# A change to a kernel

A Trainium2 kernel in raw Bass for eight cores. Each change is traced through the code before it is run; then its result is given, and at the end why.

## The inputs

From the reference program:

~~~python
D_MODEL = 1024
BATCH = 4
SEQ = 4096
DEPTH = 1
ATTN_HEADS = 4
ATTN_HEAD_DIM = 64
ATTN_WIDTH = ATTN_HEADS * 2 * ATTN_HEAD_DIM
CONV_WIDTH = D_MODEL // 2
CONV_K = 3
Q_BLOCK = 128
NORM_EPS = 1e-6
LAMBDA_PARAM_STD = 0.1
IN_SPLITS = (
    ATTN_WIDTH,
    ATTN_WIDTH,
    ATTN_WIDTH,
    ATTN_WIDTH,
    CONV_WIDTH,
    CONV_WIDTH,
    CONV_WIDTH,
    CONV_WIDTH,
    D_MODEL,
    D_MODEL,
)
IN_COLS = sum(IN_SPLITS)
kernel_name = "hybrid_diffattn_shortconv_gated_merge"
def setup_inputs(seed: int = 0) -> dict:
    key = jax.random.key(seed)
    ks = jax.random.split(key, 16)
    f32 = jnp.float32
    nrm = lambda k, shape, s: jax.random.normal(k, shape, f32) * s
    return {
        "x": nrm(ks[0], (BATCH, SEQ, D_MODEL), 1.0),
        "w_in": nrm(ks[1], (DEPTH, D_MODEL, IN_COLS), D_MODEL ** -0.5),
        "lambda_q1": nrm(ks[2], (DEPTH, ATTN_HEAD_DIM), LAMBDA_PARAM_STD),
        "lambda_k1": nrm(ks[3], (DEPTH, ATTN_HEAD_DIM), LAMBDA_PARAM_STD),
        "lambda_q2": nrm(ks[4], (DEPTH, ATTN_HEAD_DIM), LAMBDA_PARAM_STD),
        "lambda_k2": nrm(ks[5], (DEPTH, ATTN_HEAD_DIM), LAMBDA_PARAM_STD),
        "subln_gain": 1.0 + nrm(ks[6], (DEPTH, 2 * ATTN_HEAD_DIM), 0.02),
        "conv_w": nrm(ks[7], (DEPTH, CONV_K, CONV_WIDTH), CONV_K ** -0.5),
        "w_attn_o": nrm(ks[8], (DEPTH, ATTN_WIDTH, D_MODEL), ATTN_WIDTH ** -0.5),
        "w_conv_o": nrm(ks[9], (DEPTH, CONV_WIDTH, D_MODEL), CONV_WIDTH ** -0.5),
        "b_merge": nrm(ks[10], (DEPTH, 2 * D_MODEL), 0.01),
        "w_out": nrm(ks[11], (DEPTH, D_MODEL, D_MODEL), D_MODEL ** -0.5),
        "g_pre": 1.0 + nrm(ks[12], (DEPTH, D_MODEL), 0.02),
        "g_post": 1.0 + nrm(ks[13], (DEPTH, D_MODEL), 0.02),
    }
~~~

## The kernel

This version passes the check below. Parts that the changes do not touch are left out, as marked.

~~~python
import contextlib
import math
import ml_dtypes
import numpy as np
import concourse.bass as bass
import concourse.mybir as mybir
from concourse.bass_utils import run_bass_kernel_spmd
F32 = mybir.dt.float32
BF16 = mybir.dt.bfloat16
AF = mybir.ActivationFunctionType
ALU = mybir.AluOpType
D = 1024
KC = 8
# ... lines 14 to 16 left out
EPS = 1e-6
LAM_INIT = 0.8 - 0.6 * math.exp(-0.3 * 0)
SLOPES = [2.0 ** (-8.0 * (i + 1) / 4) for i in range(4)]
NPT = 4
NZ = 2
NR = 6
NX = 10
# ... lines 24 to 30 stand in the diff
BACKLOG = 3.5
AHEAD_MAX = 0.5
# ... lines 33 to 39 stand in the diff
BLOCKS.append((2, 0))
NBLK = len(BLOCKS)
# ... lines 42 to 57 stand in the diff
    def diag(dl, place=None):
        return [(4 * s + dl, [(qb, qb if place is None else place) for qb in range(dl, 4)], True)]
    ds = [diag(1) + diag(3, 0), diag(2), diag(0)]
    if s == 0:
        return [ds[2], ds[0], ds[1]]
    gu = []
    for k in range(4):
# ... lines 65 to 67 left out
S_ORDER = [3, 0, 2, 1]
UNITS = []
# ... lines 70 to 73 left out
NG = len(GROUPS)
PIECES = [(n, kds) for n in range(NU) for kds in PIECE_KDS]
PIECES_OF = [[p for p, (n, _) in enumerate(PIECES) if n == u] for u in range(NU)]
MASKED = [n for n in range(NU) if any(dg for _, _, dg in UNITS[n][3])]
def ncols(n):
    return sum(len(cols) for _, cols, _ in UNITS[n][3])
def exp_calls(p):
    n, kds = PIECES[p]
    _, s, h, segs, _, _ = UNITS[n]
    at = {}
    for j, cols, _ in segs:
        for qb, cb in cols:
            at[cb] = float(SLOPES[h] * 256.0 * (j - (4 * s + qb if h == 0 else 4 * s + 1.5)))
# ... lines 87 to 95 left out
def av_list(n, kds, masked):
    _, s, h, segs, first, _ = UNITS[n]
    order = []
    for j, cols, dg in segs:
        for k, (qb, cb) in enumerate(cols):
            if (dg and k == 0) == masked:
                order += [(kd, m, qb, cb, j) for kd in kds for m in range(2)]
    if first:
        order.sort(key=lambda x: (2 if x[1] == 0 else 0) + (x[2] == 3) * (1 if x[1] else -1))
# ... lines 105 to 135 stand in the diff
MERGE_W = 20
SIDE_STEPS = {"kq": 8, "z": 8, "tr": 1, "halo": 2, "cc": 8, "cx": 8, "cb": 8, "zc": 8}
SIDE_MM = {"kq": 0.2155, "z": 0.228, "tr": 0.24, "halo": 0.22, "cc": 0.2155, "cx": 0.2155, "cb": 0.2155, "zc": 0.2155}
NSIDE = len(KQ_LATE) + NG + NG - 1 + 4 + 4 * 16
def deal():
    order = {"pe": [], "act": [], "dve": [], "pool": []}
    clock = {"pe": 0.0, "act": 0.0, "dve": 0.0, "pool": 0.0}
    lag = {"pe": 0.22, "act": 0.13, "dve": 0.13, "pool": 0.15}
    end = {}
    def did(eng, item, cost):
        order[eng].append(item)
        clock[eng] += cost
        end[item] = clock[eng] + lag[eng]
    def when(*items):
        t = 0.0
        for it in items:
            if it not in end:
                return None
            t = max(t, end[it])
        return t
# ... lines 156 to 163 left out
    nx = {"qk": 0, "av": 0, "exp": 0, "z": 0, "tr": 0, "mask": 0, "comb": 0, "w": 0, "conv": 0}
# ... lines 165 to 209 left out
    while True:
# ... lines 211 to 213 left out
        eng = min(clock, key=lambda k: (clock[k], k))
        now = clock[eng]
        cands = []
        if eng == "pe":
            p = nx["qk"]
            if p < len(PIECES):
# ... lines 220 to 227 left out
                _, s, h, segs, first, last = UNITS[n]
# ... lines 229 to 257 left out
            if order["pe"] and order["pe"][-1][0] == "qk" and order["pe"][-1][1] == PIECES_OF[PIECES[order["pe"][-1][1]][0]][0]:
                cands = [c for c in cands if c[2] and c[2][0] == "qk"]
            ready = [c for c in cands if c[0] <= now and c[2]]
# ... lines 261 to 265 left out
            if ready:
                def rank(c):
                    kind = c[2][0]
# ... lines 269 to 309 left out
            else:
# ... lines 311 to 323 left out
                cost = SIDE_MM[x[0]]
# ... lines 325 to 377 left out
        if eng == "dve":
            for item in vec:
# ... lines 380 to 421 left out
                elif kind == "gate":
# ... lines 423 to 426 left out
                    cost, rank = 0.36, 3.5
                elif kind == "zgain":
                    t = when(("z_in", item[1]))
                    cost, rank = 0.68, 4
                elif kind == "tap":
                    q, k = item[1], item[2]
                    need = [("cx_in", q)]
# ... lines 434 to 439 left out
                    cost, rank = (0.49 if k == 2 else 0.75), (1.5 if ("cb", q // 4, q % 4) in sides else TAP_RANK)
                elif kind == "cgate":
                    t = when(("zc_in", item[1]))
                    cost, rank = 0.7, 5
# ... lines 444 to 448 left out
            cands = [c for c in cands if c[2] == heads[c[2][0]]]
            ready = [c for c in cands if c[0] <= now]
# ... lines 451 to 455 left out
            item, cost = ready[0][2:]
            vec.remove(item)
            did("dve", item, cost)
            kind = item[0]
# ... lines 460 to 491 left out
        for item in pool_q:
            if item[0] == "halo_in":
                need, cost = [("cx_in", item[1])], 0.4
                if item[1] >= 2:
                    need.append(("tap", item[1] - 2, 0))
            elif item[0] == "rs":
                need, cost = [("ms", item[1])], 1.25
            else:
                need, cost = [], 0.6
# ... lines 501 to 503 left out
        ready = [c for c in cands if c[0] <= now]
# ... lines 505 to 508 left out
        item, cost = ready[0][1:]
# ... lines 510 to 516 left out
class Once:
    def __init__(self, engine):
        self.engine = engine
        self.seen = {}
    def wait_ge(self, sem, value):
        if self.seen.get(id(sem), 0) < value:
            self.seen[id(sem)] = value
            self.engine.wait_ge(sem, value)
def build_program():
    nc = bass.Bass("TRN2", target_bir_lowering=False)
    def din(name, shape, dt=F32):
        return nc.dram_tensor(name, list(shape), dt, kind="ExternalInput").ap()
# ... lines 529 to 546 left out
    order, SIDES, SIDE_BANK = deal()
# ... lines 548 to 552 left out
    for item in order["pe"]:
        if item[0] in ("av", "avm"):
# ... lines 555 to 565 left out
    with contextlib.ExitStack() as st:
        K = 1024
        ARENA_BYTES = 212736
        arena = st.enter_context(nc.sbuf_tensor("arena", [128, ARENA_BYTES // 2], BF16))
        psum = st.enter_context(nc.psum_tensor("psum", [128, 8, 512], F32))
        def reg(off, nbytes, dt):
            assert off + nbytes <= ARENA_BYTES, (off, nbytes)
            a = arena[:, off // 2:(off + nbytes) // 2]
            return a.bitcast(F32) if dt == F32 else a
# ... lines 575 to 607 left out
        V = reg(v_off, 33280, BF16).rearrange("p (j h e) -> p j h e", j=32, h=4)
        kt_off = take(32 * K)
        KT = [reg(kt_off + h * 8 * K, 8 * K, BF16) for h in range(4)]
# ... lines 611 to 620 left out
        PT = [reg(a, 4 * K, BF16).rearrange("p (a q) -> p a q", a=4) for a in (pt_off, pt_off + 4 * K, pt_off + 8 * K, spare_off)[:NPT]]
        late_ring = [take(2 * K), take(2 * K)]
        r0 = o
        take(20 * K)
        hTp = [reg(take(8 * K), 8 * K, BF16).rearrange("p (a b) -> p a b", a=KC) for _ in range(2)]
        wk = [reg(take(2 * K), 2 * K, BF16).rearrange("p (a b) -> p a b", a=KC) for _ in range(4)]
        wq = [reg(take(2 * K), 2 * K, BF16).rearrange("p (a b) -> p a b", a=KC) for _ in range(2)]
        wv = [reg(take(2 * K), 2 * K, BF16).rearrange("p (a b) -> p a b", a=2) for _ in range(4)]
# ... lines 629 to 635 stand in the diff
        lam_t = reg(r0 + 19 * K + 512, 512, F32)
        onesf = reg(r0 + 19 * K, 512, F32)
        assert o <= ARENA_BYTES, o
        o = r0
        ring = [reg(a, 2 * K, BF16).rearrange("p (a b) -> p a b", a=KC) for a in [take(2 * K) for _ in range(4)] + late_ring]
        wz_off = take(8 * K)
        wz = reg(wz_off, 8 * K, BF16).rearrange("p (a b) -> p a b", a=KC)
# ... lines 643 to 647 left out
        prod = [reg(take(2112), 2080, F32).rearrange("p (b n) -> p b n", b=4) for _ in range(2)]
        ut = [reg(take(2 * K), 2 * K, F32).rearrange("p (b n) -> p b n", b=4) for _ in range(2)]
        tt = [reg(take(2 * K), 2 * K, F32) for _ in range(2)]
        zr = [reg(take(2 * K), 2 * K, F32) for _ in range(2)]
        tt += [reg(take(2 * K), 2 * K, F32) for _ in range(2)]
        assert o <= ARENA_BYTES, o
        yT = reg(kt_off, 32 * K, BF16).rearrange("p (j t) -> p j t", j=KC)
# ... lines 655 to 661 left out
        S_S1 = small[:, 4:5]
        S_S2 = small[:, 5:6]
        S_E1 = small[:, 6:7]
        S_E2 = small[:, 7:8]
        S_NLAM = small[:, 8:9]
# ... lines 667 to 678 left out
        d_x = [sem(f"x_landed{b}") for b in range(NX)]
        d_gcol = sem("gain_landed")
        d_fsc = sem("fsc_landed")
        d_wv = [sem(f"wv_landed{q}") for q in range(4)]
# ... lines 683 to 697 left out
        s_sum = sem("square_sums")
        s_hi = sem("sums_rounded")
        s_lo = sem("sums_rest")
        s_sqmm = sem("sums_spread")
# ... lines 702 to 709 left out
        s_lamsum = sem("lambda_sums")
        s_lamexp = sem("lambda_exps")
        s_lam = sem("lambda_set")
# ... lines 713 to 764 left out
        def kq_dst(what, kd, t, h):
            if what == "k":
                c0 = (kd * 4 + t) * 512
# ... lines 768 to 779 left out
        def sync_program(engine):
            sp = Once(engine)
            def x_load(n):
                if n >= NX:
                    sp.wait_ge(s_normed, normed(n - NX))
                w = KC * tokens_of(n)
                engine.dma_start(out=xr[:, n % NX, :, :].rearrange("p a b -> p (a b)")[:, 0:w], in_=x_source(n)).then_inc(d_x[n % NX], 16)
# ... lines 787 to 791 left out
            sp.wait_ge(d_wv[0], 16)
            x_load(3)
            sp.wait_ge(d_wv[2], 16)
# ... lines 795 to 827 left out
        def tensor_program(engine):
            pe = Once(engine)
            def sums_of_block(n):
                pe.wait_ge(s_onesf, 1)
                pe.wait_ge(s_square, n + 1)
                if n >= 2:
                    pe.wait_ge(s_root, n - 1)
                for kc in range(KC):
                    mm = engine.matmul(bank(n % 2)[:, 0:128], lhsT=onesf, rhs=squares[n % 2][:, kc * 128:(kc + 1) * 128],
                                       start=(kc == 0), stop=(kc == KC - 1))
                mm.then_inc(s_sqmm, 1)
            def sums_spread(k):
                w = sum(tokens_of(n) for n in STAT[k])
                pe.wait_ge(s_onesb, 1)
                pe.wait_ge(s_hi, k - FULL + 1)
                pe.wait_ge(s_lo, k - FULL + 1)
                if k >= 2:
                    pe.wait_ge(s_root, k - 1)
                engine.matmul(bank(k % 2)[:, 0:w], lhsT=onesb, rhs=sum_hi[k % 2][:, 0:w], start=True, stop=False)
                engine.matmul(bank(k % 2)[:, 0:w], lhsT=onesb, rhs=sum_lo[k % 2][:, 0:w], start=False, stop=True).then_inc(s_sqmm, 1)
            def block_ready(n):
                pe.wait_ge(s_normed, normed(n))
            def value_bank(n):
                return 2 + n if n < FIRST else 2 + n % 2
            def values(n, steps=range(KC)):
                kd, i = BLOCKS[n]
                block_ready(n)
                if n >= FIRST:
                    pe.wait_ge(s_v, n - 1)
                for kc in steps:
                    pe.wait_ge(d_wv[kc // 2], 16)
                    h = hTo[:, kc, i * 128:(i + 1) * 128] if kd == 0 else hTp[(i // 4) % 2][:, kc, (i % 4) * 128:(i % 4 + 1) * 128]
                    mm = engine.matmul(bank(value_bank(n)), lhsT=h, rhs=wv[kc // 2][:, kc % 2, :], start=(kc == 0), stop=(kc == KC - 1))
                if kc == KC - 1:
                    mm.then_inc(s_vmm, 1)
            def kq_step(what, kd, t, h, bk, kc):
                if (what, h) in KQ_RING and (what, kd, t, h) in KQ_LATE:
                    w = ring[KQ_RING[what, h]]
                else:
# ... lines 867 to 891 stand in the diff
                        pe.wait_ge(s_kq, tile - 3)
                    pe.wait_ge((d_wk if what == "k" else d_wq)[h], 16)
                    for b in range(8 * t + 4 * kd, 8 * t + 4 * kd + 4):
                        block_ready(b)
                    for kc in range(KC):
                        mm = kq_step(what, kd, t, h, 4 + tile % 4, kc)
                    mm.then_inc(s_kqmm, 1)
                    tile += 1
            for n in range(NBLK):
                block_ready(n)
            pe.wait_ge(s_v, 2 * NB)
            pe.wait_ge(s_kq, len(KQ_EARLY))
            def scores(p):
                n, kds = PIECES[p]
                _, s, h, segs, _, _ = UNITS[n]
                for what, kd, t, hh in KQ_LATE:
                    if hh == h and (what == "k" or t == s):
                        pe.wait_ge(s_out, side_at["kq", what, kd, t, hh] + 1)
                for kd in kds:
# ... lines 911 to 915 left out
                    for j, cols, _ in segs:
                        kcol = (kd * 16 + j) * 128
                        q0, c0, w = cols[0][0], cols[0][1], len(cols)
                        for m in range(2):
                            mm = engine.matmul(psum[:, 2 * kd + m, c0 * 128:(c0 + w) * 128], lhsT=KT[h][64 * m:64 * m + 64, kcol:kcol + 128],
                                               rhs=QT[h][64 * m:64 * m + 64, s * 512 + q0 * 128:s * 512 + (q0 + w) * 128],
                                               start=True, stop=True, skip_group_check=True)
                mm.then_inc(s_score, 1)
            opened = {}
            def products(n, kds, masked):
# ... lines 926 to 930 left out
                for kd, m, qb, cb, j in av_list(n, kds, masked):
# ... lines 932 to 937 left out
                    mm = engine.matmul(acc, lhsT=PT[n % NPT][:, 2 * kd + m, cb * 128:(cb + 1) * 128], rhs=V[:, kd * 16 + j, h, :],
                                       start=(opened.get(bk) != g), stop=last, skip_group_check=True)
                    opened[bk] = g
                mm.then_inc(s_av, 1)
            def side_step(i, k):
# ... lines 943 to 950 left out
                if x[0] == "kq":
                    if (x[1], x[4]) in KQ_RING:
                        pe.wait_ge(d_ring[KQ_RING[x[1], x[4]]], 16)
                    mm = kq_step(*x[1:], bk, k)
                elif x[0] == "z":
# ... lines 956 to 958 left out
                    for kc in range(4 * (k % 2), 4 * (k % 2) + 4):
                        i0 = (4 * s + qb) * 128
                        mm = engine.matmul(bank(bk)[:, qb * 128:(qb + 1) * 128], lhsT=hTo[:, kc, i0:i0 + 128], rhs=wz[:, kc, h * 128:(h + 1) * 128],
                                           start=(qb == 0 and kc == 0), stop=(kc == KC - 1), skip_group_check=True)
                elif x[0] == "tr":
# ... lines 964 to 966 left out
                    for qb in range(4):
                        mm = engine.transpose(bank_bf16(bk)[:, qb * 128:(qb + 1) * 128], gat[g % 2][:, qb, :], identb)
                elif x[0] == "halo":
                    w = CONV_W + 4 * x[1] + k
                    pe.wait_ge(d_ring[w % NR], ring_landed(w))
                    for kc in range(KC):
                        mm = engine.matmul(bank(bk)[:, 32 * k:32 * k + 32], lhsT=ring[w % NR][:, kc, :], rhs=hTh[:, kc, :],
                                           start=(k == 0 and kc == 0), stop=(kc == KC - 1), skip_group_check=True)
                else:
# ... lines 976 to 978 left out
                    mm = engine.matmul(bank(bk), lhsT=ring[w % NR][:, k, :], rhs=hTo[:, k, S_ORDER[t] * 512:(S_ORDER[t] + 1) * 512],
                                       start=(k == 0), stop=(k == KC - 1))
                if k == SIDE_STEPS[x[0]] - 1:
                    mm.then_inc(s_full, 1)
# ... lines 983 to 997 left out
            for m in range(NM):
# ... lines 999 to 1006 left out
                for br in range(2):
                    if m == LAST_TURN and br == 1:
                        pe.wait_ge(s_gate, 4 * NG)
                        pe.wait_ge(s_mprod, 2 * (m - 2) + 2)
                        for qb in range(4):
                            mm = engine.transpose(bank_bf16(b0 + 3)[:, qb * 128:(qb + 1) * 128], gat[(NG - 1) % 2][:, qb, :], identb)
                        mm.then_inc(s_lastturn, 1)
# ... lines 1014 to 1016 left out
                    for kc in range(KC):
                        mm = engine.matmul(bank(b0 + br), lhsT=ring[(w + br) % NR][:, kc, :], rhs=hTo[:, kc, t * 512:(t + 1) * 512],
                                           start=(kc == 0), stop=(kc == KC - 1))
                    mm.then_inc(s_gatemm, 1)
                pe.wait_ge(d_ring[(w + 2) % NR], ring_landed(w + 2))
                for br, half in ((0, gattnT), (1, gconvT)):
# ... lines 1023 to 1034 left out
                    for c in range(4):
                        mm = engine.matmul(bank(b0 + 2 + br), lhsT=ring[(w + 2) % NR][:, 4 * br + c, :], rhs=half[:, c, t * 512:(t + 1) * 512],
                                           start=(c == 0), stop=(c == 3))
                    mm.then_inc(s_branch, 1)
            pe.wait_ge(d_wo, 16)
            for n in range(NB):
# ... lines 1041 to 1048 left out
                for half in range(2):
                    for j in range(KC):
                        mm = engine.matmul(bank(b0 + half), lhsT=yT[:, j, i * 128:(i + 1) * 128], rhs=wo[:, j, half * 512:(half + 1) * 512],
                                           start=(j == 0), stop=(j == KC - 1))
                    mm.then_inc(s_omm, 1)
        def scalar_program(engine):
            act = Once(engine)
            def square(n):
                if n >= NBLK:
                    return
                w = KC * tokens_of(n)
                act.wait_ge(d_x[n % NX], x_landed(n))
                if n >= 2:
                    wait_sums(act, n - 2)
                engine.activation(out=squares[n % 2][:, 0:w], in_=xr[:, n % NX, :, :].rearrange("p a b -> p (a b)")[:, 0:w],
                                  func=AF.Square).then_inc(s_square, 1)
            def round_sums(k):
# ... lines 1066 to 1072 stand in the diff
                act.wait_ge(s_sqmm, k + 1)
# ... lines 1074 to 1111 stand in the diff
                if n >= NPT:
                    act.wait_ge(s_av, unit_rank[n - NPT])
                for a0, a1, c0, c1, bias in exp_calls(p):
                    ins = engine.activation(out=PT[n % NPT][:, a0:a1, c0 * 128:c1 * 128], in_=psum[:, a0:a1, c0 * 128:c1 * 128],
                                            func=AF.Exp, bias=bias, scale=0.125)
                ins.then_inc(s_prob, 1)
            def side_tanh(i):
# ... lines 1119 to 1129 left out
            for item in order["act"]:
                if item[0] == "exp":
                    exponentials(item[1])
                elif item[0] == "copy_a":
# ... lines 1134 to 1137 left out
                    engine.copy(out=raw[:, 0, 0:3, :], in_=bank(4)[:, 0:390].rearrange("p (q e) -> p q e", q=3)).then_inc(s_copya, 1)
# ... lines 1139 to 1166 left out
            out_root(n)
            act.wait_ge(s_tail, 5)
            i = OUT[n]
            engine.dma_start(out=out_own[i * 128:(i + 1) * 128, 512:1024], in_=ostage[n % NOS][:, 512:1024]).then_inc(d_last[1], 16)
        def vector_program(engine):
            ve = Once(engine)
            def rest_of_sums(k):
# ... lines 1174 to 1180 stand in the diff
                kd, i = BLOCKS[n0]
                ve.wait_ge(s_root, k + 1)
                engine.reciprocal(out=rms[k % 2][:, 0:w], in_=roots[k % 2][:, 0:w]).then_inc(s_recip, 1)
                ve.wait_ge(s_recip, k + 1)
                ve.wait_ge(d_gcol, 16)
                if kd == 1 and i >= 8:
                    ve.wait_ge(s_kqmm, partner_keys_used(i // 4 - 2))
                    ve.wait_ge(s_vmm, 8 * (i // 4 - 2) + 8)
                for kc in range(KC):
                    if kd == 0:
                        dst = hTo[:, kc, i * 128:i * 128 + w]
                    elif kd == 1:
                        dst = hTp[(i // 4) % 2][:, kc, (i % 4) * 128:(i % 4) * 128 + w]
                    else:
                        dst = hTh[:, kc, :]
                    if kd == 2:
                        src = xr[:, n0 % NX, :, :].rearrange("p a b -> p (a b)")[:, kc * 32:kc * 32 + 32]
                    else:
                        src = xr[:, n0 % NX:n0 % NX + len(STAT[k]), kc, :]
                        dst = dst.rearrange("p (a b) -> p a b", b=128)
                    in1 = rms[k % 2][:, 0:w] if kd == 2 else rms[k % 2][:, 0:w].rearrange("p (a b) -> p a b", b=128)
                    engine.scalar_tensor_tensor(out=dst, in0=src, scalar=gcol[:, kc:kc + 1], in1=in1, op0=ALU.mult,
                                                op1=ALU.mult).then_inc(s_normed, 1)
            def store_values(n):
                kd, i = BLOCKS[n]
                ve.wait_ge(d_fsc, 16)
                ve.wait_ge(s_vmm, n + 1)
# ... lines 1208 to 1230 stand in the diff
                    engine.scalar_tensor_tensor(out=lam_t[:, 64:128], in0=lamt[:, 128:192], scalar=1.0, in1=lamt[:, 192:256],
                                                op0=ALU.mult, op1=ALU.mult, accum_out=S_S2).then_inc(s_lamsum, 1)
                    engine.tensor_scalar(out=gainb, in0=gainb, scalar1=float(0.5 * (1.0 - LAM_INIT)), scalar2=None,
                                         op0=ALU.mult).then_inc(s_scaled, 1)
                    engine.tensor_scalar(out=cw, in0=cw, scalar1=0.5, scalar2=None, op0=ALU.mult).then_inc(s_scaled, 1)
                    engine.tensor_scalar(out=bm, in0=bm, scalar1=0.5, scalar2=None, op0=ALU.mult).then_inc(s_scaled, 1)
                    ve.wait_ge(s_lamexp, 2)
                    engine.tensor_tensor(out=S_NLAM, in0=S_E2, in1=S_E1, op=ALU.subtract).then_inc(s_lam, 1)
                    ve.wait_ge(s_lam, 1)
                    engine.tensor_scalar(out=S_NLAM, in0=S_NLAM, scalar1=float(-LAM_INIT), scalar2=None, op0=ALU.add).then_inc(s_lam, 1)
            ve.wait_ge(s_lam, 2)
            ve.wait_ge(s_scaled, 3)
            def mask_diagonals(n):
                cbs = sorted(cols[0][1] for _, cols, dg in UNITS[n][3] if dg)
                lo, w = cbs[0], len(cbs)
                pt = PT[n % NPT]
                if w == 1:
                    pv, mv = pt[:, :, lo * 128:(lo + 1) * 128], mask
                else:
                    pv = pt[:, :, lo * 128:(lo + w) * 128].rearrange("p a (b q) -> p a b q", b=w)
# ... lines 1251 to 1253 left out
            def take_side(i):
# ... lines 1255 to 1262 left out
                elif x[0] == "z":
# ... lines 1264 to 1267 left out
                    engine.scalar_tensor_tensor(out=sz[g % NZ].rearrange("p b n -> p (b n)"), in0=tt[tanh_slot(x)], scalar=1.0, in1=bank(bk),
                                                op0=ALU.add, op1=ALU.mult).then_inc(s_out, 1)
# ... lines 1270 to 1297 left out
            def tap(q, k):
# ... lines 1299 to 1306 left out
                else:
                    ve.wait_ge(s_halo, q + 1)
                    ve.wait_ge(s_tap, 3 * q + 2 - k)
                    engine.scalar_tensor_tensor(out=ut[b], in0=prod[b][:, :, k:k + 128], scalar=cw[:, 3 * c + k:3 * c + k + 1], in1=ut[b],
                                                op0=ALU.mult, op1=ALU.add).then_inc(s_tap, 1)
            def conv_gate(q):
                c, t = q // 4, q % 4
                ve.wait_ge(s_out, side_at["zc", c, t] + 1)
                engine.scalar_tensor_tensor(out=gconvT[:, c, S_ORDER[t] * 512:(S_ORDER[t] + 1) * 512], in0=tt[tanh_slot(("zc", c, t))], scalar=1.0, in1=zr[t % 2],
                                            op0=ALU.add, op1=ALU.mult).then_inc(s_cgate, 1)
# ... lines 1317 to 1322 left out
            def map_weights(g):
# ... lines 1324 to 1329 left out
                engine.tensor_reduce(out=L.rearrange("p (m q) -> p m q", m=2), in_=raw[:, :, :, 128:130], axis=mybir.AxisListType.X,
                                     op=ALU.add).then_inc(s_lsum, 1)
# ... lines 1332 to 1336 left out
            def combine(g, qb):
                ob = g % 2
                ve.wait_ge(s_lsum, 3 * g + 3)
                engine.scalar_tensor_tensor(out=oraw[ob][:, qb, :], in0=raw[:, 1, qb, 0:128], scalar=S_LL[ob][:, qb:qb + 1],
                                            in1=raw[:, 0, qb, 0:128], op0=ALU.mult, op1=ALU.add).then_inc(s_comb, 1)
# ... lines 1342 to 1347 left out
            def head_mean(g):
# ... lines 1349 to 1352 left out
                engine.tensor_scalar(out=S_MS[ob], in0=S_MS[ob], scalar1=1.0 / 128, scalar2=EPS, op0=ALU.mult, op1=ALU.add).then_inc(s_ms, 1)
# ... lines 1354 to 1388 left out
            for m in range(NM):
# ... lines 1390 to 1394 left out
                for br in range(2):
# ... lines 1396 to 1398 left out
                    engine.scalar_tensor_tensor(out=tmp[u], in0=tmp[u], scalar=1.0, in1=bank(4 * (m % 2) + 2 + br),
                                                op0=ALU.add, op1=ALU.mult).then_inc(s_mprod, 1)
            ve.wait_ge(d_gpost, 16)
            for n in range(NB - 1):
# ... lines 1403 to 1410 left out
                if n == NB - 2:
# ... lines 1412 to 1414 left out
                    engine.tensor_tensor(out=ostage[b], in0=ostage[b], in1=xres[b], op=ALU.add).then_inc(s_oadd, 1)
# ... lines 1416 to 1422 left out
            engine.tensor_tensor(out=ssf[:, n:n + 1], in0=ssf[:, n:n + 1], in1=ssf[:, n + 1:n + 2], op=ALU.add).then_inc(s_tail, 1)
# ... lines 1424 to 1428 left out
            for half in range(2):
                cols = slice(half * 512, half * 512 + 512)
                engine.scalar_tensor_tensor(out=ostage[b][:, cols], in0=ostage[b][:, cols], scalar=rsf[:, n:n + 1], in1=xres[b][:, cols],
                                            op0=ALU.mult, op1=ALU.add).then_inc(s_tail, 1)
        def gpsimd_program(engine):
            po = Once(engine)
# ... lines 1435 to 1438 left out
            po.wait_ge(d_x[0], 16)
            for q in range(4):
                engine.dma_start(out=wv[q], in_=w_wide[0][:, q * 1024:(q + 1) * 1024].rearrange("p (a b) -> p a b", a=2)).then_inc(d_wv[q], 16)
            def halve_squares(n):
                w = tokens_of(n)
                sq = squares[n % 2]
                k = STAT_OF[n]
                c0 = 128 * (n - STAT[k][0])
                n0 = n - FULL
                po.wait_ge(s_square, n + 1)
                engine.tensor_tensor(out=sq[:, 0:4 * w], in0=sq[:, 0:4 * w], in1=sq[:, 4 * w:8 * w], op=ALU.add).then_inc(s_level, 1)
# ... lines 1450 to 1468 stand in the diff
                    for kd in range(2):
                        engine.tensor_copy(out=V[:, kd * 16:kd * 16 + 16, :, 128:130],
                                           in_=fone[:, kd * 8:kd * 8 + 8].rearrange("p (h e) -> p h e", h=4).unsqueeze(1).broadcast_to(
                                               [128, 16, 4, 2])).then_inc(s_ones, 1)
            po.wait_ge(s_normed, KC * NSTAT)
            engine.dma_start(out=wz, in_=w_wide[1].rearrange("p (a b) -> p a b", a=KC)).then_inc(d_wz, 16)
# ... lines 1475 to 1480 left out
            po.wait_ge(s_vmm, 2 * NB)
            for w in range(4, 6):
                weight(w)
            for item in order["pool"]:
                if item[0] == "halo_in":
                    q = item[1]
                    c, t = q // 4, q % 4
                    po.wait_ge(s_out, side_at["halo", c] + 1)
                    if q >= 2:
                        po.wait_ge(s_tap, 3 * (q - 2) + 3)
                    engine.tensor_copy(out=prod[t % 2][:, :, 0:2], in_=hpair[:, 4 * S_ORDER[t]:4 * S_ORDER[t] + 4, :]).then_inc(s_halo, 1)
                elif item[0] == "rs":
                    g = item[1]
                    ob = g % 2
                    po.wait_ge(s_ms, 2 * g + 2)
                    if g >= 2:
                        po.wait_ge(s_gate, 4 * (g - 2) + 4)
                    engine.tensor_tensor(out=S_RS[ob], in0=S_MS[ob], in1=S_NEGH, op=ALU.pow).then_inc(s_rs, 1)
                    po.wait_ge(s_rs, 2 * g + 1)
                    engine.tensor_tensor(out=S_RS[ob], in0=S_RS[ob], in1=S_R[ob][:, 0:4], op=ALU.mult).then_inc(s_rs, 1)
                else:
                    w = item[1]
                    if w - NR < CONV_W:
                        last_tile = [i for i, x in enumerate(SIDES) if x[0] == "kq" and KQ_RING.get((x[1], x[4])) == w - NR][-1]
                        po.wait_ge(s_full, last_tile + 1)
                    else:
                        c, k = (w - NR - CONV_W) // 4, (w - NR) % 4
                        po.wait_ge(s_full, side_at[("cc", "cx", "cb", "zc")[k], c, 3] + 1)
                    weight(w)
            po.wait_ge(s_av, len(av_rank))
            engine.dma_start(out=wo, in_=wo_r.rearrange("p (j n) -> p j n", j=KC)).then_inc(d_wo, 16)
            for m in range(NM):
                j, t = m // 4, S_ORDER[m % 4]
                u = (2 * m) % 8
                po.wait_ge(s_mprod, 2 * m + 2)
                engine.tensor_tensor(out=yT[:, j, t * 512:(t + 1) * 512], in0=tmp[u], in1=tmp[u + 1], op=ALU.add).then_inc(s_y, 1)
                if m % 4 == 3:
                    for w in range(MERGE_W + 3 * j + NR, MERGE_W + 3 * j + NR + 3):
                        if w < len(w_order):
                            po.wait_ge(s_branch, 2 * m + 2)
                            weight(w)
            engine.memset(S_EPSD, 4.0 * EPS).then_inc(s_eps4, 1)
            for n in range(NB - 2):
                b = n % NOS
                po.wait_ge(d_xres[b], 16 * (n // NOS + 1))
                po.wait_ge(s_oscale, n + 1)
                engine.tensor_tensor(out=ostage[b], in0=ostage[b], in1=xres[b], op=ALU.add).then_inc(s_oadd, 1)
        with nc.Block() as block:
            @block.sync
            def _(engine):
                sync_program(engine)
            @block.scalar
            def _(engine):
                scalar_program(engine)
            @block.tensor
            def _(engine):
                tensor_program(engine)
            @block.vector
            def _(engine):
                vector_program(engine)
            @block.gpsimd
            def _(engine):
# ... lines 1543 to 1553 left out
def kernel(x, w_in, lambda_q1, lambda_k1, lambda_q2, lambda_k2, subln_gain, conv_w,
# ... lines 1555 to 1579 left out
    for r in range(2):
# ... lines 1581 to 1586 left out
        hi = bf(f)
        lo = bf(f - hi.astype(np.float32))
        per_r.append((mask, f.reshape(128, 8), np.ascontiguousarray(np.stack([hi, lo], axis=3).reshape(128, 16))))
# ... lines 1590 to 1601 left out
        in_maps.append(dict(x_perm=x_perm, x_turn=x_turn, x_halo=x_halo, mask=per_r[r][0], fsc=per_r[r][1], fone=per_r[r][2],
                            **shared))
# ... lines 1604 to 1610 left out
~~~

## The check

Each version is built for the chip and then run in the instruction-level simulator with its race detector on. The run must end, and the outputs must be finite and agree with the reference within bounds. A version can fail by a data race, a semaphore race, a deadlock, NaN or inf, wrong values, a read of memory that it has not written, or a refusal by the build. The simulator fills memory that was never written with NaN and refuses most reads of bytes that still belong to an earlier tile.

## Change 1, to the kernel above

~~~diff
--- before.py
+++ after.py
@@ -24,7 +24,11 @@
 NOS = 4
 FIRST = 4
 FULL = 4
-SINGLE = 8
+SINGLE = 12
+EARLY_TILES = 30
+X_AT = (4.4, 7.0, 10.0, 14.0, 18.0, 21.0, 24.5, 28.0, 31.5, 35.0)
+WEIGHT_AT = {"v": (9.0, 11.5, 14.0, 16.5), "k": (20.0, 23.0, 26.5, 30.0), "q": (33.5, 37.0)}
+RECIPROCAL = 0.0045
 PIECE_KDS = ((0,), (1,))
 Z_AHEAD = 0
 PACE = 0.05
@@ -33,7 +37,6 @@
 CONV_LAG = 1
 TAP_RANK = 5
 JOIN_LEAD = 0.35
-KQ_QUOTA = 1.0
 BLOCKS = []
 for t_ in range(4):
     BLOCKS += [(0, 4 * t_ + d_) for d_ in range(4)] + [(1, 4 * t_ + d_) for d_ in range(4)]
@@ -42,16 +45,6 @@
 STAT = [[n] for n in range(SINGLE)] + [[n, n + 1] for n in range(SINGLE, NBLK - 1, 2)] + [[NBLK - 1]]
 STAT_OF = {n: k for k, blocks in enumerate(STAT) for n in blocks}
 NSTAT = len(STAT)
-def groups_to(n, lead, step):
-    return STAT_OF[min(n + min(lead, 1 + (n - FIRST + 1) // step), NBLK - 1)]
-def norm_to(n):
-    return groups_to(n, 5, 3)
-def spread_to(n):
-    return groups_to(n, 7, 2)
-def rest_to(n):
-    return spread_to(min(n + 1, NBLK - 1))
-def square_to(n):
-    return STAT[rest_to(min(n + 1, NBLK - 1))][-1]
 def group_units(s):
     def full(j):
         return [(j, [(qb, qb) for qb in range(4)], False)]
@@ -105,31 +98,142 @@
     elif h:
         order.sort(key=lambda x: (x[0], x[1]))
     return order
-def key_query_steps():
-    waiting, more, steps, quota = [], [], [[] for _ in range(NBLK)], 0.0
-    for n in range(NBLK):
-        kd, i = BLOCKS[n]
-        quota += 0.0 if n < 4 else KQ_QUOTA
-        while quota >= 1.0 and (waiting or more) and n < NBLK - 1:
-            quota -= 1.0
-            steps[n].append((waiting or more).pop(0))
-        if kd == 2:
-            steps[n] += waiting
-        elif i % 4 == 3:
-            t = i // 4
-            if kd == 0:
-                waiting.append(("k", 0, t, 0))
-                more += [("k", 0, t, h) for h in range(1, 4)] + [("q", 0, t, 1)]
-            else:
-                waiting += [("k", 1, t, h) for h in range(4) if t < 3 or h == 0] + [("q", 0, t, 0)]
-    return steps
+def width(k):
+    return 32 if k == NSTAT - 1 else 128 * len(STAT[k])
+def deal_blocks():
+    order = {"pe": [], "act": [], "dve": [], "pool": []}
+    clock = {"pe": 0.0, "act": 0.0, "dve": 0.0, "pool": 0.0}
+    lag = {"pe": 0.3, "act": 0.25, "dve": 0.25, "pool": 0.3}
+    end = {}
+    for n in range(NX):
+        end["x", n] = X_AT[n]
+    nx = {"square": 0, "hi": FULL, "root": 0, "lo": FULL, "norm": 0, "store": 0, "sum": 0, "tree": FULL, "copy": 0}
+    step = {n: 0 for n in range(FIRST)}
+    must = [("k", 0, 0, 0)]
+    for t in range(4):
+        must += [("k", 0, t, 0)] * (t > 0) + [("q", 0, t, 0)] + [("k", 1, t, h) for h in range(4) if t < 3 or h == 0]
+    more = [x for t in range(4) for x in [("k", 0, t, h) for h in range(1, 4)] + [("q", 0, t, 1)]]
+    tiles = []
+    value = 0
+    def chunk(x):
+        return 2 * x[2] + x[1]
+    def did(eng, item, cost):
+        order[eng].append(item)
+        clock[eng] = round(clock[eng] + cost, 6)
+        end[item] = clock[eng] + lag[eng]
+    def when(*items):
+        t = 0.0
+        for it in items:
+            if it not in end:
+                return None
+            t = max(t, end[it])
+        return t
+    def block_in(n):
+        return ("norm", STAT_OF[n])
+    while nx["norm"] < NSTAT or value < NBLK - 1 or len(tiles) < EARLY_TILES or nx["copy"] < len(tiles) or nx["store"] < NBLK - 1:
+        eng = min(clock, key=lambda k: (clock[k], k))
+        now = clock[eng]
+        cands = []
+        def offer(rank, item, cost, *need):
+            t = when(*need)
+            if t is not None:
+                cands.append((t, rank, item, cost))
+        if eng == "pe":
+            mm = 0.2158 * (2 if now < 13.0 else 1)
+            k = nx["sum"]
+            if k < NSTAT:
+                need = [("root", k - 2)] if k >= 2 else []
+                if k < FULL:
+                    offer(0, ("sum", k), 8 * mm, ("square", k), *need)
+                else:
+                    offer(0, ("sum", k), width(k) / 1200.0 + 0.1, ("lo", k), *need)
+            for n in range(FIRST):
+                q = step[n]
+                if q < 4 and all(step[m] > q or (m > n and step[m] >= 0) for m in range(n)):
+                    t = when(block_in(n))
+                    if t is not None:
+                        cands.append((max(t, WEIGHT_AT["v"][q]), 1 + n, ("part", n, q), 2 * mm))
+            n = value
+            if FIRST <= n < NBLK - 1:
+                offer(10 * STAT_OF[n // 4 * 4] + 8, ("value", n), 8 * mm + 0.05, block_in(n), ("store", n - 2))
+            if value >= FIRST and len(tiles) < EARLY_TILES:
+                for rank, x in [(0, x) for x in must if x not in tiles] + [(1000, x) for x in more if x not in tiles]:
+                    c = chunk(x)
+                    need = [block_in(n) for n in range(4 * c, 4 * c + 4)]
+                    if len(tiles) >= 4:
+                        need.append(("copy", len(tiles) - 4))
+                    else:
+                        need.append(("store", FIRST - 1))
+                    left = EARLY_TILES - len(tiles) - sum(1 for y in must if y not in tiles)
+                    t = when(*need)
+                    if t is not None and (rank == 0 or left > 0):
+                        cands.append((max(t, WEIGHT_AT[x[0]][x[3]]), rank + 10 * STAT_OF[4 * c] + 9, ("tile", x), 8 * mm + 0.05))
+        elif eng == "act":
+            n = nx["square"]
+            if n < NBLK:
+                need = [("x", n)]
+                if n >= 2:
+                    need.append(("sum", n - 2) if n - 2 < FULL else ("tree", n - 2))
+                offer(2, ("square", n), 1.01 if n < NBLK - 1 else 0.4, *need)
+            k = nx["hi"]
+            if k < NSTAT:
+                offer(1, ("hi", k), 0.11 + width(k) / 1200.0, ("tree", STAT[k][-1]), ("sum", k - 2))
+            k = nx["root"]
+            if k < NSTAT:
+                offer(0, ("root", k), 0.11 + width(k) / 1200.0, ("sum", k), *([("norm", k - 2)] if k >= 2 else []))
+            k = nx["copy"]
+            if k < len(tiles):
+                offer(1.5, ("copy", k), 0.54, ("tile", tiles[k]))
+        elif eng == "dve":
+            k = nx["lo"]
+            if k < NSTAT:
+                offer(0, ("lo", k), 0.13 + width(k) / 960.0, ("hi", k), ("sum", k - 2))
+            n = nx["store"]
+            if n < NBLK - 1:
+                offer(1, ("store", n), 0.72, ("part", n, 3) if n < FIRST else ("value", n))
+            k = nx["norm"]
+            if k < NSTAT:
+                need = [("root", k)]
+                kd, i = BLOCKS[STAT[k][0]]
+                if kd == 1 and i >= 8:
+                    t2 = i // 4 - 2
+                    need += [("value", n) if n >= FIRST else ("part", n, 3) for n in range(8 * t2 + 4, 8 * t2 + 8)]
+                    need += [("tile", x) for x in must if x[0:3] == ("k", 1, t2)]
+                offer(2, ("norm", k), 0.2 + width(k) * RECIPROCAL + KC * (0.062 + width(k) / 960.0), *need)
+        else:
+            n = nx["tree"]
+            if n < NBLK:
+                k = STAT_OF[n]
+                offer(0, ("tree", n), 2.6 if n < NBLK - 1 else 1.0, ("square", n), *([("lo", k - 4)] if k >= FULL + 4 else []))
+        ready = [c for c in cands if c[0] <= now]
+        if not ready:
+            clock[eng] = round(max(now + 0.02, min([c[0] for c in cands] + [now + 0.3])), 6)
+            assert now < 1000.0
+            continue
+        t, rank, item, cost = min(ready, key=lambda c: c[1])
+        did(eng, item, cost)
+        kind = item[0]
+        if kind == "part":
+            step[item[1]] += 1
+            if item[2] == 3:
+                value = item[1] + 1
+        elif kind == "value":
+            value += 1
+        elif kind == "tile":
+            tiles.append(item[1])
+        else:
+            nx[kind] += 1
+        if kind == "norm":
+            for n in STAT[item[1]]:
+                if n + NX < NBLK:
+                    end["x", n + NX] = max(end["x", n + NX - 1] + 1.9, end[item] + 3.5)
+    return order, tiles
 def late_tiles(early):
     out = []
     for h in range(1, 4):
         out += [("k", 1, 3, h)] + [("k", 0, t, h) for t in range(4)] + [("q", 0, t, h) for t in S_ORDER]
     return [x for x in out if x not in early]
-KQ_STEPS = key_query_steps()
-KQ_EARLY = [x for step in KQ_STEPS for x in step]
+BLOCK_ORDER, KQ_EARLY = deal_blocks()
 KQ_LATE = late_tiles(KQ_EARLY)
 KQ_RING = {("k", 2): 0, ("q", 2): 1, ("k", 3): 2, ("q", 3): 3}
 CONV_W = 4
@@ -629,7 +733,7 @@
         xr = reg(pt_off, 40 * K, F32).rearrange("p (n a b) -> p n a b", n=NX, a=KC)
         assert pt_off + 40 * K <= r0 + 13 * K
         squares = [reg(qt_off + (2 + i) * 4 * K, 4 * K, F32) for i in range(2)]
-        sums = [reg(r0 + (13 + i) * K, K, F32) for i in range(2)]
+        sums = [reg(kt_off + a, K, F32) for a in (15 * K, 23 * K, 31 * K, 11 * K)]
         roots = [reg(r0 + (15 + i) * K, K, F32) for i in range(2)]
         rms = [reg(r0 + (17 + i) * K, K, F32) for i in range(2)]
         sum_hi, sum_lo = [[reg(take(512), 512, BF16) for _ in range(2)] for _ in range(2)]
@@ -867,25 +971,16 @@
                     w = wk[h] if what == "k" else wq[h]
                 rhs = hTo[:, kc, t * 512:(t + 1) * 512] if kd == 0 else hTp[t % 2][:, kc, :]
                 return engine.matmul(bank(bk), lhsT=w[:, kc, :], rhs=rhs, start=(kc == 0), stop=(kc == KC - 1))
-            sums_of_block(0)
-            sums_of_block(1)
-            values(0, range(0, 4))
-            sums_of_block(2)
-            values(1, range(0, 4))
-            values(0, range(4, 6))
-            values(1, range(4, 6))
-            values(2, range(0, 6))
-            for n in range(3):
-                values(n, range(6, KC))
-            sums_of_block(3)
-            tile, spread = 0, FULL
-            for n in range(3, NBLK):
-                if n < NBLK - 1:
-                    values(n)
-                while spread <= spread_to(n):
-                    sums_spread(spread)
-                    spread += 1
-                for what, kd, t, h in KQ_STEPS[n]:
+            tile = 0
+            for item in BLOCK_ORDER["pe"]:
+                if item[0] == "sum":
+                    (sums_of_block if item[1] < FULL else sums_spread)(item[1])
+                elif item[0] == "part":
+                    values(item[1], range(2 * item[2], 2 * item[2] + 2))
+                elif item[0] == "value":
+                    values(item[1])
+                else:
+                    what, kd, t, h = item[1]
                     if tile < 4:
                         pe.wait_ge(s_v, FIRST)
                     if tile >= 4:
@@ -1066,7 +1161,7 @@
                 w = sum(tokens_of(n) for n in STAT[k])
                 wait_sums(act, STAT[k][-1])
                 act.wait_ge(s_sqmm, k - 1)
-                engine.copy(out=sum_hi[k % 2][:, 0:w], in_=sums[k % 2][:, 0:w]).then_inc(s_hi, 1)
+                engine.copy(out=sum_hi[k % 2][:, 0:w], in_=sums[k % 4][:, 0:w]).then_inc(s_hi, 1)
             def root(k):
                 w = sum(tokens_of(n) for n in STAT[k])
                 act.wait_ge(s_eps, 1)
@@ -1074,38 +1169,21 @@
                 if k >= 2:
                     act.wait_ge(s_recip, k - 1)
                 engine.activation(out=roots[k % 2][:, 0:w], in_=bank(k % 2)[:, 0:w], func=AF.Sqrt, bias=S_EPSD, scale=1.0 / D).then_inc(s_root, 1)
-            square(0)
-            square(1)
-            root(0)
-            square(2)
-            root(1)
-            root(2)
-            square(3)
-            root(3)
-            square(4)
-            round_sums(4)
-            tile, squared, rounded, rooted = 0, 5, 5, 4
-            for n in range(3, NBLK):
-                while rooted <= spread_to(n):
-                    root(rooted)
-                    rooted += 1
-                while rounded <= rest_to(n):
-                    while squared <= STAT[rounded][-1]:
-                        square(squared)
-                        squared += 1
-                    round_sums(rounded)
-                    rounded += 1
-                while squared <= square_to(n):
-                    square(squared)
-                    squared += 1
-                if n == NBLK - 4:
-                    act.wait_ge(s_lamsum, 2)
-                    engine.activation(out=S_E1, in_=S_S1, func=AF.Exp).then_inc(s_lamexp, 1)
-                    engine.activation(out=S_E2, in_=S_S2, func=AF.Exp).then_inc(s_lamexp, 1)
-                for what, kd, t, h in KQ_STEPS[n]:
+            for item in BLOCK_ORDER["act"]:
+                if item[0] == "square":
+                    square(item[1])
+                elif item[0] == "hi":
+                    round_sums(item[1])
+                elif item[0] == "root":
+                    root(item[1])
+                else:
+                    tile = item[1]
+                    what, kd, t, h = KQ_EARLY[tile]
                     act.wait_ge(s_kqmm, tile + 1)
                     engine.copy(out=kq_dst(what, kd, t, h), in_=bank(4 + tile % 4)).then_inc(s_kq, 1)
-                    tile += 1
+            act.wait_ge(s_lamsum, 2)
+            engine.activation(out=S_E1, in_=S_S1, func=AF.Exp).then_inc(s_lamexp, 1)
+            engine.activation(out=S_E2, in_=S_S2, func=AF.Exp).then_inc(s_lamexp, 1)
             def exponentials(p):
                 n = PIECES[p][0]
                 act.wait_ge(s_score, p + 1)
@@ -1174,7 +1252,7 @@
                 w = sum(tokens_of(n) for n in STAT[k])
                 ve.wait_ge(s_hi, k - FULL + 1)
                 ve.wait_ge(s_sqmm, k - 1)
-                engine.tensor_tensor(out=sum_lo[k % 2][:, 0:w], in0=sums[k % 2][:, 0:w], in1=sum_hi[k % 2][:, 0:w], op=ALU.subtract).then_inc(s_lo, 1)
+                engine.tensor_tensor(out=sum_lo[k % 2][:, 0:w], in0=sums[k % 4][:, 0:w], in1=sum_hi[k % 2][:, 0:w], op=ALU.subtract).then_inc(s_lo, 1)
             def norm(k):
                 w = sum(tokens_of(n) for n in STAT[k])
                 nt, n0 = tokens_of(STAT[k][0]), STAT[k][0]
@@ -1208,23 +1286,14 @@
                 fb = fsc[:, kd * 4:kd * 4 + 4].unsqueeze(2).broadcast_to([128, 4, 128])
                 engine.tensor_tensor(out=V[:, kd * 16 + i, :, 0:128], in0=bank(2 + n if n < FIRST else 2 + n % 2).rearrange("p (h e) -> p h e", h=4), in1=fb,
                                      op=ALU.mult).then_inc(s_v, 1)
-            for k in range(3):
-                norm(k)
-            for n in range(3):
-                store_values(n)
-            norm(3)
-            rest_of_sums(4)
-            made, rest = 4, 5
-            for n in range(3, NBLK):
-                if n < NBLK - 1:
-                    store_values(n)
-                while made <= norm_to(n):
-                    norm(made)
-                    made += 1
-                while rest <= rest_to(n):
-                    rest_of_sums(rest)
-                    rest += 1
-                if n == NBLK - 4:
+            for item in BLOCK_ORDER["dve"]:
+                if item[0] == "lo":
+                    rest_of_sums(item[1])
+                elif item[0] == "norm":
+                    norm(item[1])
+                else:
+                    store_values(item[1])
+                if item == ("store", NBLK - 5):
                     ve.wait_ge(d_const, 112)
                     engine.scalar_tensor_tensor(out=lam_t[:, 0:64], in0=lamt[:, 0:64], scalar=1.0, in1=lamt[:, 64:128],
                                                 op0=ALU.mult, op1=ALU.mult, accum_out=S_S1).then_inc(s_lamsum, 1)
@@ -1450,19 +1519,21 @@
                 po.wait_ge(s_level, 2 * n0 + 1)
                 engine.tensor_tensor(out=sq[:, 0:2 * w], in0=sq[:, 0:2 * w], in1=sq[:, 2 * w:4 * w], op=ALU.add).then_inc(s_level, 1)
                 po.wait_ge(s_level, 2 * n0 + 2)
-                if k >= FULL + 2:
-                    po.wait_ge(s_lo, k - FULL - 1)
-                engine.tensor_tensor(out=sums[k % 2][:, c0:c0 + w], in0=sq[:, 0:w], in1=sq[:, w:2 * w], op=ALU.add).then_inc(s_sum, 1)
+                if k >= FULL + 4:
+                    po.wait_ge(s_lo, k - FULL - 3)
+                engine.tensor_tensor(out=sums[k % 4][:, c0:c0 + w], in0=sq[:, 0:w], in1=sq[:, w:2 * w], op=ALU.add).then_inc(s_sum, 1)
             def key_weight(h):
                 engine.dma_start(out=wk[h], in_=w_chunk[4 + h].rearrange("p (a b) -> p a b", a=KC)).then_inc(d_wk[h], 16)
             def query_weight(h):
                 engine.dma_start(out=wq[h], in_=w_chunk[h].rearrange("p (a b) -> p a b", a=KC)).then_inc(d_wq[h], 16)
-            for h in range(4):
-                po.wait_ge(d_wv[h], 16)
-                key_weight(h)
+            key_weight(0)
             for n in range(FULL, NBLK):
-                if 6 <= n < 8:
-                    query_weight(n - 6)
+                if n < FULL + 3:
+                    po.wait_ge(d_x[n], 16)
+                    key_weight(n - FULL + 1)
+                elif n < FULL + 5:
+                    po.wait_ge(d_x[n], 16)
+                    query_weight(n - FULL - 3)
                 halve_squares(n)
                 if n == 12:
                     po.wait_ge(d_const, 112)
~~~

### Trace

1. Hunks in order.
 - Constants: `SINGLE` 8→12, `EARLY_TILES`, cost tables.
 - `KQ_QUOTA` and the `*_to` helpers go.
 - `deal_blocks()` replaces `key_query_steps()` and gives four engine orders plus `KQ_EARLY`.
 - `sums`: two 1 KiB buffers at r0+13K become four inside KT (kt_off + 15K, 23K, 31K, 11K).
 - Tensor loop follows `BLOCK_ORDER["pe"]`: banks 0-1 sums, 2-5 values, 4-7 tiles; `s_v`, `s_kq`, `s_kqmm`, `s_vmm`, `s_sqmm`.
 - Scalar: index `k % 4`, order from the list, the two lambda exps moved behind the whole loop (`s_lamexp`).
 - Vector: index `k % 4`, order from the list, lambda block hooked to `("store", NBLK - 5)`.
 - Pool: `s_lo` wait for four buffers; key and query weights issued between trees behind `d_x[n]`.

2. Groups. NBLK = 33. `STAT` has 12 singles, 10 pairs [12,13]…[30,31] and [32], so NSTAT = 23. Block 28 and 29 are group 20, 30 and 31 are group 21, block 32 is group 22. Pairs start even, so `n0 % 10` is at most 8 and the slice of two stays in `xr`. A pair is 256 fp32 columns, exactly 1 KiB of `sums`.

3. Do the new `sums` bytes collide with early keys? `c0 = (kd * 4 + t) * 512` makes each key chunk 1 KiB. kt_off+15K, 23K, 31K are chunk 7 of heads 1, 2, 3, i.e. ("k",1,3,h); `must` holds only h = 0 for t = 3, so these are late. kt_off+11K is ("k",0,3,1). `must` has 6+6+6+3 = 21 tiles, so 9 of `more` fit in 30. By rank those are four of t=0, four of t=1 and one of t=2; the t=3 ones rank last and are ready last. It is late too. Late tiles are built after `for n in range(NBLK): block_ready(n)`, and every norm follows the reads of its sums. Closed.

4. Reuse of `sums[k % 4]`. Group k=8 overwrites group 4's buffer: the wait is `s_lo >= 8-4-3 = 1`, which is group 4's rest. k=12: 5, group 8's rest. k=22: 15, group 18's (18-4+1 = 15). The rest waits for `s_hi`, so the ScalarE read is over as well. Closed.

5. PE banks. `value(4)` uses bank 2, last used by block 0, with `s_v >= 3`; `value(31)` uses bank 3 with `s_v >= 30`, stores 0 to 29. Tiles 0-3 use banks 4-7 behind `s_v >= 4`; tile 4 waits `s_kq >= 1`; tile 29 waits 26. Sum k waits `s_root >= k-1`. Parts q of block n need `step[m] > q` for all m < n, so `s_vmm` counts in block order. Closed.

6. Pool weights. Key h issues after `d_x[3+h]` for h = 1, 2, 3; queries 0 and 1 at n = 7, 8, behind trees 6 and 7. Those trees need squares 6 and 7, dealt near 25-29, while query tiles are dealt no earlier than 33.5 and 37. The wait on `d_x[8] >= 16` precedes tree 8, and the next load on that slot needs norm 8, which needs tree 8: no second increment can meet it. Whether the left-out sync lines wait for `d_wk` is not shown.

7. Are all waits in the engine lists modelled by `deal_blocks`? The deal places an item only once its needs have ended, which would make the lists acyclic. Squares, hi, lo, root, norm, store, value, tile and copy match their waits as printed (`partner_keys_used` is left out). The lambda instructions, however, are in no list.

8. The lambda exchange. Vector, directly after store 28 and inside the `if item == ("store", NBLK - 5)`, does the two sums (`s_lamsum` to 2), three scalings, and then `ve.wait_ge(s_lamexp, 2)`. That wait has the same indentation as the instructions of the block. The only increments of `s_lamexp` are the two exps, now after `for item in BLOCK_ORDER["act"]` has ended. So VectorE stands after store 28 until ScalarE has finished all squares, roots and all 30 copies. Previously ScalarE did the exps in its turn n = 29, matching VectorE's turn n = 29.

9. Can ScalarE finish with VectorE standing there? Its last copy needs tile 29 from PE. If any tile lies behind `value(31)` in PE order, PE stops first: `value(31)` waits `s_v >= 30`, which needs store 29, and store 29 is behind store 28 in the sequential store order.

10. The PE order near the end. Let T be the end of norm 20. Value 28 and 29 have rank 10*20+8 = 208 and become ready at T+0.25. Norm 21 costs 0.2+1.15+8*0.329 = 3.98 and, with root 21 ready, ends near T+4. Store 28 and 29 then take 0.72 each, to about T+5.4. `value(30)` has rank `10 * STAT_OF[28] + 8` = 208, starts near T+4.3 and ends near T+6; `value(31)` is then ready, rank 208. Tile ("k",1,3,0) needs group 21 and has rank 209. So value 31 goes before that tile.

11. Could a different timing save it? With PE backlogged, value 29 is done before value 30 runs for 1.78, and store 29 needs 0.3+0.72+0.25 = 1.27, so value 31 is still ready first. A VectorE item such as norm 22 in that gap could let ("k",1,3,0) slip ahead. Any `more` tile left over has rank above 1000 and would still land behind value 31. PE's required work per late chunk pair (8 values, 6 tiles, about 25) is near or above VectorE's, so leftover tiles are plausible. If norm 21 came after store 28, the copy of ("k",1,3,0) would wait on it too and close the same cycle.

12. The cycle: VectorE at `s_lamexp >= 2` → ScalarE at the copy of a final tile, `s_kqmm` → PE at `value(31)`, `s_v >= 30` → VectorE's store 29. The waits are in each engine's instruction stream, so none can be passed. The exact deal was followed only approximately, so this is strong but not absolute.

13. Weighing. Buffers, banks and semaphore thresholds close. The unmodelled lambda exchange is the fault met first, and it does not depend on run-time timing, since the lists are fixed at build. The forecast is a deadlock late in the block phase, with VectorE behind store 28.

Verdict before the run: it deadlocks (chance of passing: 14 in 100).

### Result

The version deadlocked.

~~~text
DeadlockException: Deadlock detected!
simulate(): machine quiescent with 5 timeline(s) still parked — deadlock:
  Core 0: PE waits for DVE, DVE waits for ACT, ACT waits for PE.
  Core 0: PE is stuck at I-2321 (EventSemaphore, just before kernel.py:964): s_values_stored (Sem157) is 29 and must be >= 30. DVE I-8592 (TensorTensor, kernel.py:1287) would add 1, but comes 5 instructions after I-8587, where DVE is stuck; 2 more instructions would add to it.
  Core 0: DVE is stuck at I-8587 (EventSemaphore, just before kernel.py:1307): s_lambda_exps (Sem162) is 0 and must be >= 2. ACT I-411 (Activation, kernel.py:1185) would add 1, but comes 15 instructions after I-396, where ACT is stuck; 1 more instruction would add to it.
  Core 0: ACT is stuck at I-396 (EventSemaphore, just before kernel.py:1183): s_keys_summed (Sem158) is 23 and must be >= 24. PE I-2338 (Matmult, kernel.py:973) would add 1, but comes 17 instructions after I-2321, where PE is stuck; 6 more instructions would add to it.
  Core 0: PL is stuck at I-10282 (EventSemaphore, just before kernel.py:1549): s_values_summed (Sem156) is 31 and must be >= 32. PE I-2329 (Matmult, kernel.py:964) would add 1, but comes 8 instructions after I-2321, where PE is stuck.
  Core 0: SP is stuck at I-108 (EventSemaphore, just before kernel.py:911): s_maps_combined (Sem172) is 0 and must be >= 64. DVE I-8654 (TensorScalarPtr, kernel.py:1409) would add 1, but comes 67 instructions after I-8587, where DVE is stuck; 63 more instructions would add to it.
~~~

## Trying a fix

Steps 8 and 12 found it: PE holds at `s_v` 29 of 30, DVE at `s_lamexp` 0 of 2, ACT at `s_kqmm` 23 of 24. ScalarE's exps now follow its loop, so VectorE's wait and the two `S_NLAM` instructions must follow VectorE's loop too.

~~~diff
--- before.py
+++ after.py
@@ -1304,8 +1304,8 @@
                     engine.tensor_scalar(out=cw, in0=cw, scalar1=0.5, scalar2=None, op0=ALU.mult).then_inc(s_scaled, 1)
                     engine.tensor_scalar(out=bm, in0=bm, scalar1=0.5, scalar2=None, op0=ALU.mult).then_inc(s_scaled, 1)
-                    ve.wait_ge(s_lamexp, 2)
-                    engine.tensor_tensor(out=S_NLAM, in0=S_E2, in1=S_E1, op=ALU.subtract).then_inc(s_lam, 1)
-                    ve.wait_ge(s_lam, 1)
-                    engine.tensor_scalar(out=S_NLAM, in0=S_NLAM, scalar1=float(-LAM_INIT), scalar2=None, op0=ALU.add).then_inc(s_lam, 1)
+            ve.wait_ge(s_lamexp, 2)
+            engine.tensor_tensor(out=S_NLAM, in0=S_E2, in1=S_E1, op=ALU.subtract).then_inc(s_lam, 1)
+            ve.wait_ge(s_lam, 1)
+            engine.tensor_scalar(out=S_NLAM, in0=S_NLAM, scalar1=float(-LAM_INIT), scalar2=None, op0=ALU.add).then_inc(s_lam, 1)
             ve.wait_ge(s_lam, 2)
             ve.wait_ge(s_scaled, 3)
~~~

VectorE issues stores 29 to 31 and any norm left before it waits. PE can then finish its tiles, ScalarE its copies and both exps, and the wait is met. The lambda sums still precede the exps, and `s_lam` still ends at 2. No count or buffer changes. What remains is a fault that the deadlock hid, in a left-out overlay or in the later phases, whose code the change left alone. Chance of passing: 87 in 100.

The patched version passed the check.

The pass confirms that the cycle is gone and that it hid no second fault the check sees; the patched version was not run on a chip. The patch cures the fault. It keeps all of change 1 and only makes `S_NLAM` later on VectorE. "must follow VectorE's loop too" is too strong: by the code, exps placed in ScalarE's list directly before the copy of tile 23 would also serve. Much earlier would not do: their wait on `s_lamsum` is met only after store 28, which needs earlier work of ScalarE. Neither was run.

## Why change 1 failed

The rule comes from the code and the message: an engine cannot pass a wait in its own stream. In the kernel before the change both sides stood in turn `n == NBLK - 4`: VectorE's wait after that turn's store, ScalarE's exps before that turn's tile copies. The Trainium skill's page on debugging hangs names unsatisfiable semaphore waits as a cause, so this program would hang a chip too (not run).

The trace in hindsight. The verdict before the run was right. Steps 8, 9 and 12 decided it, and they hold.

Step 10 is false on `value(30)`. Its offer also needs `("store", 28)`, which by the step's own figures ends near T+4.7 and counts from about T+4.95, so `value(30)` cannot start near T+4.3. Group 21 counts from about T+4.25, so ("k",1,3,0) could be the first ready candidate in that gap, and "value 31 goes before that tile" does not follow.

Step 11 is too strong where it says "would still land behind value 31". The deal's `min(ready, ...)` ranks only ready candidates, so a rank above 1000 does not keep a `more` tile from running while `value(31)` is not ready. `must` has 21 tiles, so at least two `more` tiles are among the 23 already done, though when they ran is not printed.

Steps 10 and 11 followed the deal approximately. The result settles that doubt: seven of 30 tiles lie behind `value(31)`. Which seven is not printed.

Steps 6 and 7 left `d_wk` waits in the sync program and `partner_keys_used` open, as left-out lines. The patched version retains that code and passed.

To carry over. When fixed per-engine orders are replaced by generated lists, find every exchange that is in no list, and either model it or check its place by hand. If one engine's increment moves behind other work in its stream, check that the wait for it does not stand before anything which that work still needs, directly or through other engines.
